# A change to a kernel

A Trainium2 kernel in raw Bass. Each change is traced through the code before it is run; then its result is given, and at the end why.

## The inputs

From the reference program:

~~~python
D_MODEL = 1024
BATCH = 1
SEQ = 256
DEPTH = 2
DEC_BATCH = 8
DEC_SEQ = 1
PAST_LEN = 2048
PAGE_SIZE = 128
D_MIX = 2 * D_MODEL
GROUP_W = D_MIX // 4
SSD_HEAD_DIM = 64
SSD_HEADS = GROUP_W // SSD_HEAD_DIM
SSD_GROUPS = 2
SSD_HPG = SSD_HEADS // SSD_GROUPS
SSD_STATE = 128
CONV_W = 4
SSD_CONV_CH = GROUP_W + 2 * SSD_GROUPS * SSD_STATE
ML_HEADS = 4
ML_HEAD_DIM = GROUP_W // ML_HEADS
MLA_HEADS = 4
MLA_NOPE = 128
MLA_ROPE = 64
MLA_V = GROUP_W // MLA_HEADS
Q_RANK = 3 * D_MODEL // 8
KV_RANK = D_MODEL // 4
ROPE_BASE = 10000.0
X_HEADS = 4
X_HEAD_DIM = GROUP_W // X_HEADS
MEM_LEN = 256
CHUNK = 128
Q_BLOCK = 128
EPS = 1e-6
IN_SIZES = (D_MIX, SSD_CONV_CH, SSD_HEADS, GROUP_W, ML_HEADS, ML_HEADS, GROUP_W, Q_RANK, KV_RANK, MLA_ROPE, GROUP_W)
D_IN = sum(IN_SIZES)
kernel_name = 'hymba_ssd_mlstm_mla_memory_decoder_step'
~~~

The reference program's inputs, by name, type and shape:

~~~text
x_prompt: float32 [1, 256, 1024]
x_sample: float32 [8, 1, 1024]
mem_prompt: float32 [1, 256, 1024]
cache_mla_latent: float32 [2, 160, 128, 256]
cache_mla_krope: float32 [2, 160, 128, 64]
cache_mem_k: float32 [2, 8, 256, 4, 128]
cache_mem_v: float32 [2, 8, 256, 4, 128]
state_ssm: float32 [2, 8, 8, 64, 128]
state_ssm_conv: float32 [2, 8, 3, 1024]
state_mlstm_C: float32 [2, 8, 4, 128, 128]
state_mlstm_n: float32 [2, 8, 4, 128]
state_mlstm_m: float32 [2, 8, 4]
state_mlstm_conv: float32 [2, 8, 3, 512]
page_table: int32 [8, 16]
norm_g: float32 [2, 1024]
w_in: float32 [2, 1024, 5328]
conv_a_w: float32 [2, 4, 1024]
conv_a_b: float32 [2, 1024]
dt_bias: float32 [2, 8]
a_log: float32 [2, 8]
d_skip: float32 [2, 8]
ssd_norm_g: float32 [2, 512]
conv_b_w: float32 [2, 4, 512]
conv_b_b: float32 [2, 512]
w_mq: float32 [2, 4, 128, 128]
w_mk: float32 [2, 4, 128, 128]
w_mv: float32 [2, 4, 128, 128]
b_i: float32 [2, 4]
b_f: float32 [2, 4]
ml_norm_g: float32 [2, 512]
q_norm_g: float32 [2, 384]
kv_norm_g: float32 [2, 256]
w_uq: float32 [2, 384, 4, 192]
w_uk: float32 [2, 256, 4, 128]
w_uv: float32 [2, 256, 4, 128]
qn_nope_g: float32 [2, 128]
qn_rope_g: float32 [2, 64]
kn_nope_g: float32 [2, 128]
kn_rope_g: float32 [2, 64]
mem_norm_g: float32 [2, 1024]
w_mem_k: float32 [2, 1024, 512]
w_mem_v: float32 [2, 1024, 512]
xk_norm_g: float32 [2, 128]
xq_norm_g: float32 [2, 128]
w_out: float32 [2, 2048, 1024]
final_norm_g: float32 [1024]
~~~

## The kernel

This version passes the check below. Parts that the changes do not touch are left out, as marked.

~~~python
import math
from contextlib import ExitStack
import numpy as np
import concourse.bass as bass
from concourse import mybir
from concourse.alu_op_type import AluOpType as ALU
F32 = mybir.dt.float32
ACT = mybir.ActivationFunctionType
LN_EXP = "natural_log_exp_and_others"
AXX = mybir.AxisListType.X
P = 128
DEPTH, D_MODEL, SEQ, NB = 2, 1024, 256, 8
T = SEQ + NB
# ... lines 14 to 16 left out
ROPE = 64
Q_TILES, KV_TILES = 3, 2
PAGES, PAGE, POOL = 16, 128, 160
# ... lines 20 to 22 left out
MLA_SCALE = (P + ROPE) ** -0.5
X_SCALE = P ** -0.5
K_SCALE = P ** -0.5
CONV, GATE, KR, CQ, CKV, XQ, OG, Z = 0, 12, 13, 14, 17, 19, 23, 27
IN_TILES = 43
CT = 12
OUT_TILES, MIX_TILES = 8, 16
NORMS = 8
IN_CHUNKS = (IN_TILES + 1) // 2
FILL = IN_TILES // 4
C_NORM, C_CW, C_CB, C_SSD, C_ML, C_Q, C_KV = 0, 8, 56, 68, 72, 76, 79
C_QNN, C_QNR, C_KNN, C_KNR, C_MEM, C_XK, C_XQ, C_D = 81, 82, 83, 84, 85, 93, 94, 95
C_FIN, C_DTB, C_ALOG, C_BI, C_BF, C_M0, C_N0, C_ST = 99, 107, 108, 109, 110, 111, 119, 151
N_PAR = C_ST + CT * 3 * NB
K_ID, K_ONE, K_MASK, K_TRI, K_ROT, K_COS, K_SIN, K_SEL, K_EXP, K_EPS = (
    0, 128, 392, 776, 1160, 1224, 1488, 1752, 2776, 3288)
N_CST = 3289
SLOT = 2048
CHUNKS = 38
R_MK, R_MV, R_UQ, R_MLQK, R_MLV, R_OUT = 22, 24, 26, 28, 29, 30
# ... lines 43 to 48 left out
    def __init__(self, sem, per_layer, before=0):
        self.sem, self.per_layer, self.before = sem, per_layer, before
    def __call__(self, l, n):
        return self.sem, l * self.per_layer + (n + self.before)
def build(nc, d):
    ctx = ExitStack()
    with ctx:
        def sb(name, shape, dt=F32):
            return ctx.enter_context(nc.sbuf_tensor(name, shape, dt))
        def sig(name, per_layer=1, before=0):
            return Signal(ctx.enter_context(nc.semaphore(name)), per_layer, before)
# ... lines 60 to 62 left out
        pt = sb("pt", [P, IN_TILES, T])
        xc = sb("xc", [P, CT, T])
# ... lines 65 to 67 left out
        kr = sb("kr", [P, 2, PAGES // 2, PAGE])
# ... lines 69 to 71 left out
        wsm = sb("wsm", [P, 2, 1024])
        wk = sb("wk", [P, 4, 260])
        par = sb("par", [P, N_PAR])
        gates = sb("gates", [SSD_HEADS, 9, T])
        softp = sb("softp", [SSD_HEADS, 2, T])
        QR = sb("QR", [ROPE, HEADS + 1, T])
# ... lines 78 to 84 left out
        gb = sb("gb", [P, 3, NB, 4])
# ... lines 86 to 90 left out
        ysa = sb("ysa", [P, NB, 4])
        ysb = sb("ysb", [P, NB, 4])
        ysd = sb("ysd", [P, NB, 4])
        pre = sb("pre", [P, 3, 32])
# ... lines 95 to 103 left out
        ps = ctx.enter_context(nc.psum_tensor("ps", [P, 8, 512], F32))
        ident = cst[:, K_ID:K_ID + P]
        ones = cst[:, K_ONE:K_ONE + P]
# ... lines 107 to 125 left out
        nsq = [t[:, 0:4 * T].rearrange("p (h t) -> p h t", h=4) for t in (scr, rows)]
# ... lines 127 to 135 left out
        asm = sm[:, 0, 0:32].rearrange("p (u i) -> p u i", u=4)
        ctxr = gates[0:4].rearrange("p a t -> p (a t)")[:, 0:NB * 256].rearrange("p (b n) -> p b n", b=NB)
        gdt, acum, wend, la, li, lf, gi, nmx, mT = (gates[:, i, :] for i in range(9))
        first = sig("first_loads")
# ... lines 140 to 146 stand in the diff
        g_raw, g_neg, g_log, g_scan, g_exp, g_wend, g_pe, g_out = (
            sig(f"gates_{x}") for x in ("raw", "neg", "log", "scan", "exp", "wend", "mm", "out"))
        conv_saved = sig("conv_saved", 16)
        m_sq, m_ss, m_rs = sig("mem_squares"), sig("mem_sums"), sig("mem_rstd")
        mem_ready = sig("mem_ready")
        n_in = sig("norm_in", 4)
        n_sq, n_ss, n_rs, n_out = (sig(f"norm_{x}", NORMS) for x in ("squares", "sums", "rstd", "out"))
# ... lines 154 to 166 left out
        lat_in = [sig("lat0_in", 16 * 32 * 4), sig("lat1_in", 16 * 32 * 4)]
# ... lines 168 to 170 left out
        q_in, cr_mm, cr_out = sig("query_in", NB), sig("context_by_feature"), sig("context_ready")
        t_mm, t_sb, pair_mm = sig("latT", 8 * NB), sig("latT_sb", 8 * NB, 1), sig("pair_mm", 8 * NB, 2)
        k_mm, k_sq, k_red = sig("key_mm", PAGES * NB), sig("key_squares", PAGES * NB, 2), sig("key_sums", PAGES * NB, 2)
        k_rs, mx_in, mx_all, s_sub = sig("key_rstd", NB), sig("max_in", NB, 2), sig("max_all", NB), sig("shifted", NB)
# ... lines 175 to 183 stand in the diff
        @block.sync
        def _(sp):
            sp.dma_start(cst[:, :], d["cst"]).then_inc(first.sem, 16)
            sp.dma_start(memn, d["memT"]).then_inc(first.sem, 16)
            sp.dma_start(xT[:, :, :], d["xT"]).then_inc(first.sem, 16)
            sp.dma_start(pages[:, :], d["pages"]).then_inc(first.sem, 16)
            sp.wait_ge(first.sem, 64)
            def one(name, i):
                return d[name][bass.ds(i, 1)].rearrange("o p n -> p (o n)")
# ... lines 193 to 205 stand in the diff
                sp.dma_start(states[:, u, 1, :], one("mlC", l * NB + b)).then_inc(st_in[u].sem, 16)
            def load_rows(l, b):
                if type(b) is not int or b:
                    sp.wait_ge(*memk_used(l, b))
                sp.dma_start(memk, one("memk", l * NB + b)).then_inc(mk_in.sem, 16)
                if type(b) is not int or b:
# ... lines 212 to 215 left out
            with sp.Fori(0, DEPTH) as l:
                sp.wait_ge(*layer_free(l, 0))
                sp.dma_start(par[:, :], one("par", l)).then_inc(par_in.sem, 16)
                sp.dma_start(memn, d["memT"]).then_inc(mem_in.sem, 16)
                small = one("wsm", l)
                sp.dma_start(wsm[:, :, :].rearrange("p a n -> p (a n)"), small[:, 1024:3072]).then_inc(wsm_in.sem, 16)
# ... lines 222 to 225 left out
                sp.dma_start(one("o_conv_old", l), par[:, C_ST:]).then_inc(saved.sem, 16)
# ... lines 227 to 231 left out
                sp.dma_start(one("o_mk", l), A1[:, 0:1024]).then_inc(kv_saved.sem, 16)
                sp.wait_ge(*mv_out(l, 1))
                sp.dma_start(one("o_mv", l), A1[:, 1024:2048]).then_inc(kv_saved.sem, 16)
# ... lines 235 to 238 left out
                sp.dma_start(one("o_kr", l), QR[:, HEADS, :]).then_inc(saved.sem, 16)
                sp.wait_ge(*g_scan(l, 1))
                sp.dma_start(one("o_m", l), mT[0:4, :]).then_inc(saved.sem, 16)
# ... lines 242 to 246 left out
                sp.dma_start(one("o_ssm", l), A1[:, 0:512]).then_inc(fin_saved.sem, 16)
                sp.dma_start(one("o_C", l), A1[:, 512:1024]).then_inc(fin_saved.sem, 16)
                sp.dma_start(one("o_n", l), A1[0:1, 1024:1536]).then_inc(fin_saved.sem, 16)
# ... lines 250 to 253 left out
                with sp.Fori(0, NB // 2 - 1) as i:
# ... lines 255 to 259 left out
                sp.dma_start(uT[:, 1024:2048], one("memv", l * NB + (NB - 1))).then_inc(mv_in.sem, 16)
                sp.wait_ge(*ns_in(l, 1))
                sp.dma_start(one("o_ns", l), par[:, C_N0:C_N0 + 32]).then_inc(saved.sem, 16)
                sp.wait_ge(*saved(l, 80))
                sp.wait_ge(*conv_saved(l, 16))
                sp.sem_inc(layer_free.sem, 1)
            sp.wait_ge(f_out.sem, 1)
            sp.dma_start(d["o_y"], u3).then_inc(y_saved.sem, 16)
# ... lines 268 to 287 stand in the diff
                        pool.wait_ge(*st_in[u](l, 32 * i + 32))
                        pool.wait_ge(*g_out(l, 1))
                        for s, factor in ((0, da[:, :, :]), (1, gb[:, 0])):
                            st = states[:, u, s, :].rearrange("p (h n) -> p h n", h=4)
# ... lines 292 to 294 left out
                        pool.wait_ge(*mx_in(l, b + 1))
                        nc.gpsimd.tensor_tensor(sm[:, u, 56:64], sm[:, u, 0:8], ones[:, 0:8], ALU.mult)
                        pool.drain()
                        nc.gpsimd.partition_all_reduce(sm[:, u, 8:16], sm[:, u, 56:64], P, bass.bass_isa.ReduceOp.max
# ... lines 299 to 305 stand in the diff
            def slot(l, n):
                pe.wait_ge(*slot_in[n % 2](l, 16 * (n // 2 + 1)))
                return ring[:, n % 2, :]
            def tile_mm(l, m, u, a, bank):
# ... lines 310 to 312 left out
                last.then_inc(pj_mm.sem, 1)
                return last
            def sums(l, k, bank, groups, width=T):
                pe.wait_ge(*n_sq(l, k + 1))
                for i, group in enumerate(groups):
                    for j, (n, t) in enumerate(group):
                        last = mm(ps[:, bank + i, 0:width], ones[0:n, :], t, start=j == 0, stop=j == len(group) - 1)
                last.then_inc(n_ss.sem, 1)
            def heads(k, n=P):
                return [[(n, nsq[k % 2][0:n, h, :])] for h in range(4)]
# ... lines 323 to 335 left out
            def masked(l, item):
                if item >= 2:
                    pe.wait_ge(*st_out(l, item - 1))
                k, q = (xc[:, 4 + item], xc[:, 6 + item]) if item < 2 else (mlk[:, item - 2], mlq[:, item - 2])
# ... lines 340 to 354 left out
            def recur(l, n):
# ... lines 356 to 363 left out
                else:
                    v = [vtok[:, m, (n - 8) * P:(n - 7) * P] for m in range(2)]
                    sets = [(ps[:, 2 + s % 2, 0:SEQ], v), (ps[:, 4 + s % 2, 0:SEQ], [ones, ones])]
# ... lines 367 to 370 left out
            def turn(l, b, u, g):
                pe.wait_ge(*t_sb(l, 8 * b + g))
                for q in range(2):
                    for c in range(2):
                        last = nc.tensor.transpose(ps[:, 0, (2 * q + c) * P:(2 * q + c + 1) * P],
                                                   latb[u][:, 2 * g + q, c * P:(c + 1) * P], ident)
                last.then_inc(t_mm.sem, 1)
            def keys(l, b, u, g):
# ... lines 379 to 381 left out
                for q in range(2):
                    j = 2 * g + q
                    pe.wait_ge(*k_sq(l, PAGES * b + (j - 1)))
                    at = 2 * u
                    for half in range(2):
                        for c in range(2):
                            last = mm(ps[:, 1 + 2 * (j % 2) + half, 0:258], latT[:, g % 2, q, c, :],
                                      wk[:, 2 * c + half, at:at + 258], start=c == 0, stop=c == 1)
                    last.then_inc(k_mm.sem, 1)
                mm(ps[:, 5 + u, 8 * g:8 * g + 8], kr[:, u, g, :],
                   qrs[:, bass.ds(b, 1), :].rearrange("p o h -> p (o h)"), start=True, stop=True).then_inc(pair_mm.sem, 1)
            def context(l, b, u):
# ... lines 394 to 396 left out
                at = 32 * u
                mm(ps[:, 7, at:at + 8], ones, sm[:, u, 16:24], start=True, stop=True)
                for j in range(PAGES):
                    mm(ps[0:4, 7, 128:384], prob[:, u, j, :], latb[u][:, j, :], start=j == 0, stop=j == PAGES - 1)
                for h in range(HEADS):
                    for m in range(2):
                        last = mm(ps[:, 7, at + 16 + h:at + 17 + h], memv[:, m, h * P:(h + 1) * P],
                                  probx[:, u, m, h:h + 1], start=m == 0, stop=m == 1)
                last.then_inc(cx_mm.sem, 1)
            def sample(l, b, u, before):
                if before is not None:
                    pe.wait_ge(*mx_in(l, b - 1))
                pe.wait_ge(*q_in(l, b + 1))
                turn(l, b, u, 0)
                for g in range(8):
# ... lines 412 to 418 stand in the diff
            for k in range(KT):
                last = mm(ps[:, 0, 0:MEM], ones, pt[:, k, 0:MEM], start=k == 0, stop=k == KT - 1)
            last.then_inc(m_ss.sem, 1)
            pe.wait_ge(m_rs.sem, 1)
            with pe.Fori(0, DEPTH) as l:
                pe.wait_ge(*layer_free(l, 0))
                pe.wait_ge(*x_sq(l, 1))
                for k in range(KT):
                    last = mm(ps[:, 4, 0:T], ones, u3[:, k, :], start=k == 0, stop=k == KT - 1)
                last.then_inc(x_ss.sem, 1)
                with pe.Fori(0, FILL) as i:
                    for u in range(2):
                        pe.wait_ge(*u_ready(l, 1))
                        pe.wait_ge(*slot_in[u](l, 16 * i + 16))
# ... lines 433 to 446 stand in the diff
                for c in range(2):
                    w = slot(l, R_MK + c).rearrange("p (h k m) -> p h k m", h=2, k=KT)
                    for h in range(2):
                        for k in range(KT):
                            last = mm(ps[:, 2 * c + h, 0:MEM], w[:, h, k, :], memn[:, k, :], start=k == 0, stop=k == KT - 1)
                    last.then_inc(slot_free.sem, 1)
                    if c == 0:
                        sums(l, 0, 4, [[(P, nsq[0][:, i, :]) for i in range(3)], [(P, nsq[1][:, i, :]) for i in range(2)],
                                       [(ROPE, nsq[0][0:ROPE, 3, :])]])
                pe.drain().then_inc(n_in.sem, 1)
                pe.wait_ge(*n_rs(l, 1))
                for c in range(2):
                    w = slot(l, R_MV + c).rearrange("p (k n) -> p k n", k=4)
# ... lines 460 to 463 left out
                    last.then_inc(slot_free.sem, 1)
                    if c == 0:
                        sums(l, 1, 4, [[(P, nsq[1][:, 2 * i:2 * i + 2, 0:MEM])] for i in range(2)], 2 * MEM)
# ... lines 467 to 469 left out
                for m in range(2):
                    t = slice(m * P, (m + 1) * P)
                    for at, k, row in ((0, 8, acum), (8, 8, gdt), (16, 8, wend), (24, 4, gi), (28, 4, lf)):
                        mm(ps[:, 4, 32 * m + at:32 * m + at + k], row[0:k, t], ident[0:k, 0:k], start=True, stop=True)
# ... lines 474 to 481 left out
                sums(l, 2, 0, heads(2))
                pe.wait_ge(*g_out(l, 1))
                pe.wait_ge(*mv_out(l, 1))
                for h in range(HEADS):
                    w = slot(l, R_UQ + h // 2)[:, 0:1152].rearrange("p (h k m) -> p h k m", h=2, k=Q_TILES)
# ... lines 487 to 490 left out
                sums(l, 3, 0, heads(3))
                pe.wait_ge(*n_rs(l, 4))
                for h in range(HEADS):
                    w = ring[:, h // 2, 0:1152].rearrange("p (h k m) -> p h k m", h=2, k=Q_TILES)
                    for k in range(Q_TILES):
                        last = mm(ps[0:ROPE, h, 0:T], w[:, h % 2, k, P:P + ROPE], pt[:, CQ + k, :],
                                  start=k == 0, stop=k == Q_TILES - 1)
                last.then_inc(n_in.sem, 1)
                pe.drain().then_inc(slot_free.sem, 2)
                pe.wait_ge(*n_out(l, 4))
                sums(l, 4, 4, heads(4, ROPE))
# ... lines 502 to 509 left out
                sums(l, 5, 0, heads(5))
                pe.wait_ge(*n_out(l, 6))
                for m in range(2):
                    for c in range(2):
                        last = mm(ps[:, 5 + m, :], pt[:, CKV + c, m * P:(m + 1) * P], wsm[:, 0, c * 512:(c + 1) * 512],
                                  start=c == 0, stop=c == 1)
                last.then_inc(lv_mm.sem, 1)
                for h in range(HEADS + 1):
                    last = mm(ps[0:ROPE, h, 0:T], cst[0:ROPE, K_ROT:K_ROT + ROPE], QR[:, h, :], start=True, stop=True)
# ... lines 519 to 523 left out
                for h in range(8):
# ... lines 525 to 527 left out
                    for m in range(2):
                        for q in range(2):
                            last = nc.tensor.transpose(ps[:, 2 + h % 2, m * 256 + q * P:m * 256 + (q + 1) * P],
                                                       att[:, h % 4, q, m * P:(m + 1) * P], ident)
# ... lines 532 to 543 left out
                for h in range(HEADS):
                    for c in range(2):
                        at = (c * 4 + h) * NB
                        mm(ps[:, 6, at:at + NB], wsm[:, 1, h * 256 + c * P:h * 256 + (c + 1) * P],
                           pre[:, 0, h * NB:(h + 1) * NB], start=True, stop=True)
                mm(ps[:, 6, 64:96], ones, pre[:, 1, :], start=True, stop=False)
                mm(ps[:, 6, 64:96], ones[0:ROPE, :], pre[0:ROPE, 2, :], start=False, stop=True).then_inc(pre_mm.sem, 1)
                for h in range(HEADS):
                    last = mm(ps[0:NB, 7, h * P:(h + 1) * P], pt[:, XQ + h, SEQ:T], ident, start=True, stop=True)
                last.then_inc(pre_mm.sem, 1)
                wq = slot(l, R_MLQK)[:, 0:1024].rearrange("p (a h m) -> p a h m", a=2, h=4)
# ... lines 555 to 557 left out
                for h in range(HEADS):
                    last = mm(ps[:, h, 0:T], wq[:, 0, h, :], xc[:, 8 + h, :], start=True, stop=True)
                last.then_inc(tok_mm.sem, 1)
                pe.wait_ge(*tok_act(l, 1))
                for h in range(HEADS):
                    last = mm(ps[:, h, 0:T], wq[:, 1, h, :], xc[:, 8 + h, :], start=True, stop=True)
                last.then_inc(tok_mm.sem, 1)
                for m in range(2):
                    for h in range(HEADS):
                        last = mm(ps[:, 4 + m, h * P:(h + 1) * P], xc[:, 8 + h, m * P:(m + 1) * P], wq[:, 1, h, :],
                                  start=True, stop=True)
                last.then_inc(tok_mm.sem, 1)
                pe.drain().then_inc(slot_free.sem, 1)
# ... lines 571 to 577 left out
                for m in range(2):
                    for h in range(4):
                        last = nc.tensor.transpose(ps[:, 2 + m, h * P:(h + 1) * P], xc[:, h, m * P:(m + 1) * P], ident)
# ... lines 581 to 583 left out
                for m in range(2):
                    for h in range(2):
                        last = nc.tensor.transpose(ps[:, 4, m * 256 + h * P:m * 256 + (h + 1) * P],
                                                   xc[:, 4 + h, m * P:(m + 1) * P], ident)
# ... lines 588 to 591 left out
                pe.drain().then_inc(slot_free.sem, 1)
                pe.wait_ge(*tok_dve(l, 2))
                for bank, tiles in ((0, xc[:, 4:8, :]), (1, mlk), (2, mlq)):
                    for h in range(4):
                        last = mm(ps[0:NB, bank, h * P:(h + 1) * P], tiles[:, h, SEQ:T], ident, start=True, stop=True)
# ... lines 597 to 627 left out
                pe.wait_ge(*lat_in[0](l, 512))
                sample(l, 0, 0, None)
                with pe.Fori(0, NB // 2 - 1) as i:
                    for u in (1, 0):
                        pe.wait_ge(*lat_in[u](l, 512 * i + (512 if u else 1024)))
                        b = 2 * i + (1 if u else 2)
# ... lines 634 to 656 stand in the diff
                        pe.wait_ge(*slot_in[c](l, 16 * i + 16 * (R_OUT // 2 + 1)))
                        pe.wait_ge(*o_out(l, 2 * i + (c - 1)))
                        w = ring[:, c, :].rearrange("p (k m) -> p k m", k=MIX_TILES)
# ... lines 660 to 666 stand in the diff
                last = mm(ps[:, 4, 0:T], ones, u3[:, k, :], start=k == 0, stop=k == KT - 1)
            last.then_inc(f_ss.sem, 1)
        @block.scalar
        def _(act):
# ... lines 671 to 675 left out
            def squares(l, k, parts):
                if k:
                    act.wait_ge(*n_ss(l, max(k - 1, 1)))
                for i, (rows_, first_tile, src, n) in enumerate(parts):
                    tiles, width = src.shape[1], src.shape[2]
                    last = fn(nsq[k % 2 if k else i % 2][0:rows_, first_tile:first_tile + tiles, 0:width],
# ... lines 682 to 694 left out
            def copy_pair(l, b, g):
                act.wait_ge(*t_mm(l, 8 * b + (g + 1)))
                act.wait_ge(*pair_mm(l, 8 * b + (g - 1)))
# ... lines 698 to 720 left out
            def sample(l, b, u, before):
                copy_pair(l, b, 0)
                if before is not None:
                    save_states(l, before, 1 - u)
                    key_roots(l, before, 1 - u)
                for g in range(8):
# ... lines 727 to 730 left out
                    if g == 1 and before is not None:
                        exps(l, before, 1 - u)
            nc.scalar.preload_act_table_set(LN_EXP)
            act.sem_inc(pj_act.sem, 2)
            act.sem_inc(t_sb.sem, 1)
            act.sem_inc(k_sq.sem, 2)
            act.wait_ge(m_ss.sem, 1)
            root(rsm[:, :], ps[:, 0, 0:MEM], 1.0 / D_MODEL).then_inc(m_rs.sem, 1)
            with act.Fori(0, DEPTH) as l:
# ... lines 740 to 742 left out
                with act.Fori(0, FILL) as i:
                    for u in range(2):
                        act.wait_ge(*pj_mm(l, 4 * i + (2 * u + 1)))
                        fn(pt[:, bass.ds(4 * i + 2 * u, 1), :].rearrange("p o t -> p (o t)"), ps[:, 2 * u, 0:T], ACT.Copy
                           ).then_inc(pj_act.sem, 1)
                for m in (40, 42):
                    act.wait_ge(*pj_mm(l, m + 1))
# ... lines 750 to 752 left out
                squares(l, 0, ((P, 0, pt[:, CQ:CQ + 3, :], 3 * P), (P, 0, pt[:, CKV:CKV + 2, :], 2 * P),
                               (ROPE, 3, pt[0:ROPE, KR:KR + 1, :], ROPE)))
# ... lines 755 to 758 left out
                for c in range(CT):
                    last = fn(xc[:, c, 0:SEQ], pt[:, c, 0:SEQ], ACT.Identity, bias=par[:, C_CB + c:C_CB + c + 1],
                              scale=par[:, C_CW + 3 * CT + c:C_CW + 3 * CT + c + 1])
# ... lines 762 to 765 left out
                fn(gsmall[:, 32:33], par[0:8, C_ALOG:C_ALOG + 1], ACT.Exp)
# ... lines 767 to 770 left out
                fn(pt[:, Z:Z + 16, :], pt[:, Z:Z + 16, :], ACT.Silu)
                fn(pt[:, OG:OG + 4, :], pt[:, OG:OG + 4, :], ACT.Sigmoid).then_inc(z_ready.sem, 1)
# ... lines 773 to 787 left out
                for k, n, at, to in ((3, P, 4, 0), (4, ROPE, 0, 4), (5, P, 4, 0)):
                    act.wait_ge(*n_in(l, k - 1))
                    squares(l, k, ((n, 0, ps[0:n, at:at + 4, 0:T], n),))
# ... lines 791 to 803 left out
                fn(xc[:, :, :], xc[:, :, :], ACT.Silu).then_inc(xc_ready.sem, 1)
# ... lines 805 to 834 left out
                act.wait_ge(*a_ready(l, 1))
# ... lines 836 to 847 left out
        def _(dve):
            tt, ts, stt = nc.vector.tensor_tensor, nc.vector.tensor_scalar, nc.vector.scalar_tensor_tensor
# ... lines 850 to 852 left out
            def over(ap, n, axis=2):
                v = ap.unsqueeze(axis)
                shape = list(v.shape)
                shape[axis] = n
                return v.broadcast_to(shape)
# ... lines 858 to 867 left out
            def rec_out(l, n):
# ... lines 869 to 875 left out
                else:
# ... lines 877 to 885 left out
                    tt(xc[:, 8 + h, 0:SEQ], ps[:, 2 + h % 2, 0:SEQ], e, ALU.mult).then_inc(ry_out.sem, 1)
# ... lines 887 to 920 left out
            def softmax_max(l, b, u):
                dve.wait_ge(*k_rs(l, b + 1))
                dve.wait_ge(*pair_mm(l, 8 * b + 8))
# ... lines 924 to 931 left out
            def softmax_shift(l, b, u):
                dve.wait_ge(*mx_all(l, b + 1))
                tt(sm[:, u, 8:12], sm[:, u, 8:12], at_b(scur, b), ALU.max)
                dve.drain()
                tt(prob[:, u], prob[:, u], over(sm[:, u, 8:12], PAGES, 1), ALU.subtract)
                tt(probx[:, u], sx[:, u], over(sm[:, u, 12:16], 2, 1), ALU.subtract)
                tt(sm[:, u, 24:28], at_b(scur, b), sm[:, u, 8:12], ALU.subtract).then_inc(s_sub.sem, 1)
            def softmax_sum(l, b, u):
                dve.wait_ge(*p_exp(l, b + 1))
                red(sm[:, u, 16:20], prob[:, u].rearrange("p j h -> p h j"), AXX, ALU.add)
                red(sm[:, u, 20:24], probx[:, u].rearrange("p m h -> p h m"), AXX, ALU.add).then_inc(p_sum.sem, 1)
            def context_out(l, b, u):
                dve.wait_ge(*cx_mm(l, b + 1))
                at = 32 * u
# ... lines 946 to 951 left out
                tt(at_b(ysd, b), ps[:, 7, at + 16:at + 20], sm[:, u, 36:40], ALU.mult).then_inc(cx_out.sem, 1)
# ... lines 953 to 977 left out
            dve.sem_inc(layer_free.sem, 4)
            dve.sem_inc(pj_dve.sem, 2)
            dve.sem_inc(k_red.sem, 2)
            dve.sem_inc(mx_in.sem, 2)
            dve.sem_inc(cx_out.sem, 2)
            dve.sem_inc(o_out.sem, 2)
            for u in range(2):
                dve.sem_inc(st_saved[u].sem, 32)
# ... lines 986 to 989 left out
            with dve.Fori(0, DEPTH) as l:
# ... lines 991 to 1001 left out
                with dve.Fori(0, FILL) as i:
                    for u in range(2):
                        dve.wait_ge(*pj_mm(l, 4 * i + (2 * u + 2)))
                        copy(pt[:, bass.ds(4 * i + (2 * u + 1), 1), :].rearrange("p o t -> p (o t)"), ps[:, 2 * u + 1, 0:T]
                             ).then_inc(pj_dve.sem, 1)
                dve.wait_ge(*pj_mm(l, 42))
# ... lines 1008 to 1016 left out
                stt(softp[0:4, 1, :], lf[0:4, :], -1.0, lf[0:4, :], ALU.mult, ALU.min).then_inc(g_neg.sem, 1)
# ... lines 1018 to 1040 left out
                scan(mT[0:4, 0:SEQ], one8[0:4], lf[0:4, 0:SEQ], 0.0, ALU.mult, ALU.add)
                tt(lf[0:4, SEQ:T], lf[0:4, SEQ:T], par[0:4, C_M0:C_M0 + NB], ALU.add)
# ... lines 1043 to 1051 left out
                tt(mT[0:4, 0:SEQ], mT[0:4, 0:SEQ], nmx[0:4, 0:SEQ], ALU.add)
# ... lines 1053 to 1058 left out
                stt(mkT, ps[:, 0:4, 0:MEM], col(C_XK), nrs[:, :, 0:MEM], ALU.mult, ALU.mult).then_inc(n_out.sem, 1)
# ... lines 1060 to 1064 left out
                copy(gb[:, :, :, :].rearrange("p k b h -> p h k b"), bank[:, 128:224].rearrange("p (h k b) -> p h k b", h=4, k=3)
# ... lines 1066 to 1068 left out
                now = xc[:, :, SEQ:T]
                t = dtmp[:, 0:96].rearrange("p (c b) -> p c b", b=NB)
                old = par[:, C_ST:].rearrange("p (c j b) -> p j c b", j=3, b=NB)
                tt(now, pt[:, 0:CT, SEQ:T], over(par[:, C_CW + 3 * CT:C_CW + 4 * CT], NB), ALU.mult)
                dve.drain()
                tt(now, now, over(par[:, C_CB:C_CB + CT], NB), ALU.add)
                for j in range(3):
                    tt(t, old[:, j], over(par[:, C_CW + j * CT:C_CW + (j + 1) * CT], NB), ALU.mult)
                    dve.drain()
                    last = tt(now, now, t, ALU.add)
# ... lines 1079 to 1082 left out
                stt(pt[:, XQ:XQ + 4, :], pt[:, XQ:XQ + 4, :], col(C_XQ), nrs, ALU.mult, ALU.mult).then_inc(n_out.sem, 1)
                dve.wait_ge(*conv_saved(l, 16))
                for k, dst, g, n, at in ((3, qn, C_QNN, P, 4), (4, QR[:, 0:4, :], C_QNR, ROPE, 0), (5, kn, C_KNN, P, 4)):
                    dve.wait_ge(*n_rs(l, k + 1))
                    stt(dst, ps[0:n, at:at + 4, 0:T], col(g, n), nrs[0:n], ALU.mult, ALU.mult).then_inc(n_out.sem, 1)
                dve.wait_ge(*r_mm(l, 1))
                t = scr[0:ROPE, 0:5 * T].rearrange("p (h t) -> p h t", h=5)
                cos, sin = (over(cst[0:ROPE, i:i + T], 5, 1) for i in (K_COS, K_SIN))
                tt(t, ps[0:ROPE, 0:5, 0:T], sin, ALU.mult)
                tt(QR[:, :, :], QR[:, :, :], cos, ALU.mult)
                dve.drain()
                tt(QR[:, :, :], QR[:, :, :], t, ALU.add).then_inc(r_out.sem, 1)
                dve.drain()
                def att_max(h):
# ... lines 1097 to 1100 left out
                    for q in range(2):
# ... lines 1102 to 1104 left out
                        else:
                            m = cst[:, K_MASK + P * (1 - q):K_MASK + P * (1 - q) + 256]
                            stt(dst, src, MLA_SCALE, m, ALU.mult, ALU.add)
                    dve.drain()
                    red(asm[:, h % 4, 0:2], att[:, h % 4], AXX, ALU.max, negate=True).then_inc(s_max.sem, 1)
                def att_out(h):
                    dve.wait_ge(*s_y(l, h + 1))
                    z = pt[:, Z + 12 + h if h < 4 else Z + 8 + h - 4, 0:SEQ]
# ... lines 1113 to 1116 left out
                for h in range(8):
                    dve.wait_ge(*s_exp(l, h + 1))
                    nc.vector.reciprocal(asm[:, h % 4, 4:6], asm[:, h % 4, 2:4])
                    dve.drain()
                    tt(att[:, h % 4], att[:, h % 4], over(asm[:, h % 4, 4:6], 256), ALU.mult).then_inc(s_p.sem, 1)
# ... lines 1122 to 1126 left out
                s8 = lambda i, n=P: pre[0:n, i, :].rearrange("p (h b) -> p h b", h=4)
                ts(s8(0), qn[:, :, SEQ:T], col(C_KNN), None, ALU.mult)
                tt(s8(1), qn[:, :, SEQ:T], kn[:, :, SEQ:T], ALU.mult)
                tt(s8(2, ROPE), QR[:, 0:4, SEQ:T], over(QR[:, HEADS, SEQ:T], 4, 1), ALU.mult).then_inc(pre_in.sem, 1)
                for half in range(2):
                    copy(qrs[ROPE * half:ROPE * (half + 1), :, 4 * half:4 * half + 4].rearrange("p b h -> p h b"),
# ... lines 1133 to 1143 left out
                tt(dtx[:, :, :], dtx[:, :, :], xc[:, 0:4, SEQ:T].rearrange("p q b -> p b q"), ALU.mult)
# ... lines 1145 to 1149 left out
                for m in range(2):
                    v = ps[:, 2 + m, :].rearrange("p (h n) -> p h n", h=8)
                    tt(x8(xtok, m), v, over(cols[:, m, 8:16], SSD_W), ALU.mult)
                    last = tt(x8(xw, m), v, over(cols[:, m, 16:24], SSD_W), ALU.mult)
                last.then_inc(tok_dve.sem, 1)
                dve.wait_ge(*tok_mm(l, 7))
                tt(wv[:, :, :].rearrange("p b h -> p h b"), ps[:, 7, 0:32].rearrange("p (h b) -> p h b", h=4),
                   gb[:, 1].rearrange("p b h -> p h b"), ALU.mult).then_inc(tok_dve.sem, 1)
                dve.drain()
                for m in range(2):
                    last = tt(vw[:, m, :].rearrange("p (h n) -> p h n", h=4), vtok[:, m, :].rearrange("p (h n) -> p h n", h=4),
                              over(cols[:, m, 28:32], P), ALU.mult)
# ... lines 1162 to 1181 left out
                sample(l, 0, 0, None)
                with dve.Fori(0, NB // 2 - 1) as i:
                    for u in (1, 0):
                        b = 2 * i + (1 if u else 2)
# ... lines 1186 to 1230 stand in the diff
                last.then_inc(n_out.sem, 1)
                dve.wait_ge(*n_rs(l, 8))
# ... lines 1233 to 1239 stand in the diff
                        dve.wait_ge(*o_mm(l, 2 * i + (c + 1)))
                        x = xT[:, bass.ds(2 * i + c, 1), :].rearrange("p o t -> p (o t)")
                        tt(x, ps[:, c, 0:T], x, ALU.add).then_inc(o_out.sem, 1)
                dve.drain().then_inc(layer_free.sem, 1)
            tt(u3, xT[:, :, :], xT[:, :, :], ALU.mult).then_inc(f_sq.sem, 1)
            dve.wait_ge(f_rs.sem, 1)
            for k in range(KT):
                last = stt(u3[:, k, :], xT[:, k, :], col(C_FIN + k), nrs[:, 0, :], ALU.mult, ALU.mult)
            last.then_inc(f_out.sem, 1)
INS = dict(
    cst=(P, N_CST), xT=(P, KT, T), memT=(P, KT, MEM), pages=(1, DEPTH * NB * PAGES),
    par=(DEPTH, P, N_PAR), wsm=(DEPTH, P, 3072), weights=(DEPTH * CHUNKS, P, SLOT),
    lat=(DEPTH * POOL, P, 256), krope=(DEPTH * POOL, ROPE, P),
    memk=(DEPTH * NB, P, 1024), memv=(DEPTH * NB, P, 1024),
    ssm=(DEPTH * NB, P, 512), mlC=(DEPTH * NB, P, 512))
OUTS = dict(
    o_y=(P, KT, T), o_lat=(DEPTH, P, 2, T), o_kr=(DEPTH, ROPE, T), o_mk=(DEPTH, P, 1024), o_mv=(DEPTH, P, 1024),
# ... lines 1257 to 1259 left out
def constants():
# ... lines 1261 to 1270 left out
    half = ROPE // 2
    for k in range(half):
        c[half + k, K_ROT + k] = -1.0
        c[k, K_ROT + half + k] = 1.0
    pos = np.concatenate([np.arange(SEQ), np.full(NB, PAGES * PAGE)]).astype(np.float32)
    inv = (np.float32(10000.0) ** (-np.arange(half, dtype=np.float32) * np.float32(2.0) / np.float32(ROPE))).astype(np.float32)
    ang = (inv[:, None] * pos[None]).astype(np.float32)
    c[0:ROPE, K_COS:K_COS + T] = np.tile(np.cos(ang), (2, 1))
    c[0:ROPE, K_SIN:K_SIN + T] = np.tile(np.sin(ang), (2, 1))
# ... lines 1280 to 1284 left out
def lay_in(x):
# ... lines 1286 to 1310 left out
    d["par"] = np.concatenate(
# ... lines 1312 to 1319 left out
    d["wsm"] = np.concatenate([uk, uv, ukT], -1)
# ... lines 1321 to 1325 left out
    krp = np.concatenate([krp, np.zeros((L, D_MODEL, P - ROPE), np.float32)], -1)
# ... lines 1327 to 1334 left out
    out = x["w_out"].reshape(L, MIX_TILES, P, OUT_TILES, P).transpose(0, 3, 2, 1, 4)
    weights = np.zeros((L, CHUNKS, P, SLOT), np.float32)
    first = 0
    for part, chunks in ((w_in, IN_CHUNKS), (mk, 2), (mv, 2), (uq, 2), (ml, 2), (out, OUT_TILES)):
# ... lines 1339 to 1341 left out
    d["weights"] = weights.reshape(L * CHUNKS, P, SLOT)
    d["lat"] = x["cache_mla_latent"].reshape(-1, P, 256)
    d["krope"] = x["cache_mla_krope"].reshape(-1, P, ROPE).swapaxes(1, 2)
# ... lines 1345 to 1387 left out
~~~

## The check

Each version is built for the chip and then run in the instruction-level simulator with its race detector on. The run must end, and the outputs must be finite and agree with the reference within bounds. A version can fail by a data race, a semaphore race, a deadlock, NaN or inf, wrong values, a read of memory that it has not written, or a refusal by the build. The simulator fills memory that was never written with NaN and refuses most reads of bytes that still belong to an earlier tile.

## Change 1, to the kernel above

~~~diff
--- before.py
+++ after.py
@@ -140,7 +140,7 @@
         layer_free = sig("layer_free", 4, 4)
         par_in, wsm_in, mem_in = sig("par_in", 16), sig("wsm_in", 32), sig("mem_in", 16)
         slot_in = [sig("slot0_in", 16 * CHUNKS // 2), sig("slot1_in", 16 * CHUNKS // 2)]
-        slot_free = sig("slot_free", CHUNKS, 2)
+        slot_free = sig("slot_free", 8)
         x_sq, x_ss, x_rs, u_ready = sig("x_squares"), sig("x_sums"), sig("x_rstd"), sig("u_ready")
         pj_mm, pj_act, pj_dve = sig("proj_mm", IN_TILES), sig("proj_act", 22, 2), sig("proj_dve", 21, 2)
         conv_a, conv_d, xc_ready, z_ready = sig("conv_tap3"), sig("conv_done"), sig("xc_ready"), sig("z_ready")
@@ -175,9 +175,9 @@
         p_exp, p_sum, cx_mm, cx_out = sig("probs", NB), sig("prob_sums", NB), sig("context", NB, 2), sig("context_out", NB, 2)
         rows_used, memk_used, decayed, st_new = (
             sig("rows_used", NB), sig("memk_used", NB), sig("decayed", NB), sig("state_new", NB))
-        ns_in, uv_mm, a_ready = sig("nstate_in"), sig("uv_mm"), sig("sample_out")
+        ns_in, nq_mm, uv_mm, a_ready = sig("nstate_in"), sig("nstate_q"), sig("uv_mm"), sig("sample_out")
         mixed = sig("mixed")
-        o_mm, o_out = sig("out_mm", OUT_TILES), sig("out_add", OUT_TILES, 2)
+        o_mm, o_out = sig("out_mm", OUT_TILES, 2), sig("out_add", OUT_TILES, 2)
         saved, kv_saved = sig("saved", 16 * 5), sig("memory_saved", 32)
         f_sq, f_ss, f_rs, f_out, y_saved = sig("fin_sq"), sig("fin_ss"), sig("fin_rs"), sig("fin_norm"), sig("y_saved")
         block = ctx.enter_context(nc.Block())
@@ -193,13 +193,16 @@
             def load_pages(l, b, u):
                 places = [sp.value_load(pages[0:1, bass.ds(l * (NB * PAGES) + (b * PAGES + j), 1)],
                                         min_val=0, max_val=DEPTH * POOL - 1) for j in range(PAGES)]
+                if type(b) is not int or b:
+                    sp.wait_ge(*pair_mm(l, 8 * (b - 1)))
+                for j, page in enumerate(places):
+                    half = ROPE * (j // 8)
+                    sp.dma_start(kr[half:half + ROPE, u, j % 8, :], one("krope", page)).then_inc(lat_in[u].sem, 16)
                 sp.wait_ge(*cx_mm(l, b - 1))
                 if type(b) is not int or b:
                     sp.dma_start(uT[:, 1024:2048], one("memv", l * NB + (b - 1))).then_inc(mv_in.sem, 16)
                 for j, page in enumerate(places):
                     sp.dma_start(latb[u][:, j, :], one("lat", page)).then_inc(lat_in[u].sem, 16)
-                    half = ROPE * (j // 8)
-                    sp.dma_start(kr[half:half + ROPE, u, j % 8, :], one("krope", page)).then_inc(lat_in[u].sem, 16)
             def load_states(l, b, u, k):
                 sp.wait_ge(*st_saved[u](l, 32 * k))
                 sp.dma_start(states[:, u, 0, :], one("ssm", l * NB + b)).then_inc(st_in[u].sem, 16)
@@ -268,20 +271,26 @@
             sp.wait_ge(y_saved.sem, 16)
         @block.gpsimd
         def _(pool):
-            def chunk(l, n, u, wide=2048):
-                pool.wait_ge(*slot_free(l, n - 1))
+            def chunk(l, n, u, free, wide=2048):
+                pool.wait_ge(*free)
                 weights = d["weights"][bass.ds(pool.snap(CHUNKS * l + n), 1)].rearrange("o p n -> p (o n)")
                 pool.dma_start(ring[:, u, 0:wide], weights[:, 0:wide]).then_inc(slot_in[u].sem, 16)
             with pool.Fori(0, DEPTH) as l:
-                with pool.Fori(0, R_UQ // 2) as i:
+                for u in range(2):
+                    chunk(l, u, u, o_mm(l, u - 1))
+                with pool.Fori(1, R_MK // 2) as i:
                     for u in range(2):
-                        chunk(l, 2 * i + u, u)
+                        chunk(l, 2 * i + u, u, pj_mm(l, 4 * i + (2 * u - 2)))
                 for u in range(2):
-                    chunk(l, R_UQ + u, u, 1152)
+                    chunk(l, R_MK + u, u, pj_mm(l, IN_TILES - 1 + u))
                 for u in range(2):
-                    chunk(l, R_MLQK + u, u, 1024)
+                    chunk(l, R_MV + u, u, slot_free(l, 1 + u))
                 for u in range(2):
-                    chunk(l, R_OUT + u, u)
+                    chunk(l, R_UQ + u, u, slot_free(l, 3 + u), 1152)
+                for u in range(2):
+                    chunk(l, R_MLQK + u, u, slot_free(l, 5 + u), 1024)
+                for u in range(2):
+                    chunk(l, R_OUT + u, u, slot_free(l, 7 + u))
                 with pool.Fori(0, NB // 2) as i:
                     for u in range(2):
                         b = 2 * i + u
@@ -299,7 +308,7 @@
                                                        ).then_inc(mx_all.sem, 1)
                 with pool.Fori(1, OUT_TILES // 2) as i:
                     for c in range(2):
-                        chunk(l, 2 * i + (R_OUT + c), c)
+                        chunk(l, 2 * i + (R_OUT + c), c, o_mm(l, 2 * i + (c - 1)))
         @block.tensor
         def _(pe):
             mm = nc.tensor.matmul
@@ -412,7 +421,7 @@
                     keys(l, b, u, g)
                     if g == 2 and before is not None:
                         context(l, before, 1 - u)
-            pe.sem_inc(slot_free.sem, 2)
+            pe.sem_inc(o_mm.sem, 2)
             pe.sem_inc(pair_mm.sem, 2)
             pe.sem_inc(cx_mm.sem, 2)
             pe.wait_ge(m_sq.sem, 1)
@@ -433,14 +442,11 @@
                         for a in range(2):
                             pe.wait_ge(*(pj_dve if a else pj_act)(l, 2 * i + (u - 1)))
                             tile_mm(l, None, u, a, 2 * u + a)
-                        pe.drain().then_inc(slot_free.sem, 1)
                 for m in range(4 * FILL, IN_TILES):
                     if m % 2 == 0:
                         slot(l, m // 2)
                     pe.wait_ge(*(pj_dve if m % 2 else pj_act)(l, m // 2 - 1))
                     tile_mm(l, m, (m // 2) % 2, m % 2, m % 4)
-                    if m % 2 or m == IN_TILES - 1:
-                        pe.drain().then_inc(slot_free.sem, 1)
                 pe.wait_ge(*mem_ready(l, 1))
                 pe.wait_ge(*pj_act(l, 22))
                 pe.wait_ge(*pj_dve(l, 21))
@@ -634,23 +640,23 @@
                         sample(l, b, u, b - 1)
                 pe.wait_ge(*lat_in[1](l, 2048))
                 sample(l, NB - 1, 1, NB - 2)
+                pe.wait_ge(*ns_in(l, 1))
+                mm(ps[:, 0, 0:32], ones, pre[:, 0, :], start=True, stop=True).then_inc(nq_mm.sem, 1)
                 context(l, NB - 1, 1)
-                pe.wait_ge(*ns_in(l, 1))
-                mm(ps[:, 0, 0:32], ones, pre[:, 0, :], start=True, stop=True)
+                sums(l, 6, 4, [[(P, nsq[0][:, 2 * i + j, :]) for j in range(2)] for i in range(2)])
+                sums(l, 7, 0, heads(7))
                 pe.wait_ge(*cx_out(l, NB))
                 for c in range(2):
                     for b in range(NB):
                         at = (c * NB + b) * 4
-                        last = mm(ps[:, 2, at:at + 4], ctxr[:, b, c * P:(c + 1) * P], ident[0:4, 0:4], start=True, stop=True)
+                        last = mm(ps[:, 6, at:at + 4], ctxr[:, b, c * P:(c + 1) * P], ident[0:4, 0:4], start=True, stop=True)
                 last.then_inc(cr_mm.sem, 1)
                 pe.wait_ge(*cr_out(l, 1))
                 for h in range(HEADS):
                     for c in range(2):
-                        last = mm(ps[:, 1, h * NB:(h + 1) * NB], wsm[:, 0, c * 512 + h * P:c * 512 + (h + 1) * P],
+                        last = mm(ps[:, 6, 64 + h * NB:64 + (h + 1) * NB], wsm[:, 0, c * 512 + h * P:c * 512 + (h + 1) * P],
                                   ctxall[:, c, h, :], start=c == 0, stop=c == 1)
                 last.then_inc(uv_mm.sem, 1)
-                sums(l, 6, 4, [[(P, nsq[0][:, 2 * i + j, :]) for j in range(2)] for i in range(2)])
-                sums(l, 7, 0, heads(7))
                 with pe.Fori(0, OUT_TILES // 2) as i:
                     for c in range(2):
                         pe.wait_ge(*mixed(l, 1))
@@ -660,7 +666,6 @@
                         for k in range(MIX_TILES):
                             last = mm(ps[:, c, 0:T], w[:, k, :], pt[:, Z + k, :], start=k == 0, stop=k == MIX_TILES - 1)
                         last.then_inc(o_mm.sem, 1)
-                        pe.drain().then_inc(slot_free.sem, 1)
                 pe.drain().then_inc(layer_free.sem, 1)
             pe.wait_ge(f_sq.sem, 1)
             for k in range(KT):
@@ -1186,45 +1191,44 @@
                         sample(l, b, u, b - 1)
                 sample(l, NB - 1, 1, NB - 2, more=False)
                 softmax_max(l, NB - 1, 1)
-                softmax_shift(l, NB - 1, 1)
-                softmax_sum(l, NB - 1, 1)
                 n0 = par[:, C_N0:C_N0 + 32].rearrange("p (h b) -> p h b", h=4)
                 by = lambda ap: ap.rearrange("p b h -> p h b")
                 tt(n0, n0, by(gb[:, 0]), ALU.mult)
                 tt(s8(1), mlk[:, :, SEQ:T], by(gb[:, 1]), ALU.mult)
+                softmax_shift(l, NB - 1, 1)
                 dve.drain()
                 tt(n0, n0, s8(1), ALU.add)
                 dve.drain()
                 tt(s8(0), n0, mlq[:, :, SEQ:T], ALU.mult).then_inc(ns_in.sem, 1)
+                softmax_sum(l, NB - 1, 1)
+                tt(xc[:, 0:4, SEQ:T], xc[:, 0:4, SEQ:T], over(par[:, C_D:C_D + 4], NB), ALU.mult)
+                dve.drain()
+                tt(xc[:, 0:4, SEQ:T], xc[:, 0:4, SEQ:T], by(ysa[:, :, :]), ALU.add)
+                dve.wait_ge(*nq_mm(l, 1))
+                den = ps[:, 0, 0:32].rearrange("p (h b) -> p h b", h=4)
+                stt(s8(1), den, -1.0, by(gb[:, 2]), ALU.mult, ALU.max)
+                dve.drain()
+                tt(s8(1), den, s8(1), ALU.max)
+                dve.drain()
+                nc.vector.reciprocal(s8(1), s8(1))
+                dve.drain()
+                tt(xc[:, 8:12, SEQ:T], by(ysb[:, :, :]), s8(1), ALU.mult)
+                tt(xc[:, 0:4, :], xc[:, 0:4, :], pt[:, Z:Z + 4, :], ALU.mult)
+                dve.drain()
+                tt(xc[:, 8:12, :], xc[:, 8:12, :], pt[:, OG:OG + 4, :], ALU.mult).then_inc(a_ready.sem, 1)
                 context_out(l, NB - 1, 1)
-                dve.wait_ge(*cr_mm(l, 1))
+                dve.drain()
+                z = pt[:, Z + 12:Z + 16, SEQ:T]
+                tt(z, by(ysd[:, :, :]), z, ALU.mult)
                 nc.vector.reciprocal(dens[:, :, :], dens[:, :, :])
                 t = dtmp[:, 0:64].rearrange("p (c b h) -> p c b h", c=2, b=NB)
                 tt(t, pt[:, CKV:CKV + 2, SEQ:T].unsqueeze(3).broadcast_to([P, 2, NB, 4]), over(owns[:, :, :], 2, 1), ALU.mult)
                 dve.drain()
-                tt(t, ps[:, 2, 0:64].rearrange("p (c b h) -> p c b h", c=2, b=NB), t, ALU.add)
+                dve.wait_ge(*cr_mm(l, 1))
+                tt(t, ps[:, 6, 0:64].rearrange("p (c b h) -> p c b h", c=2, b=NB), t, ALU.add)
                 dve.drain()
                 tt(ctxall[:, :, :, :].rearrange("p c h b -> p c b h"), t, over(dens[:, :, :], 2, 1), ALU.mult
                    ).then_inc(cr_out.sem, 1)
-                dve.wait_ge(*uv_mm(l, 1))
-                den = ps[:, 0, 0:32].rearrange("p (h b) -> p h b", h=4)
-                stt(s8(1), den, -1.0, by(gb[:, 2]), ALU.mult, ALU.max)
-                dve.drain()
-                tt(s8(1), den, s8(1), ALU.max)
-                dve.drain()
-                nc.vector.reciprocal(s8(1), s8(1))
-                dve.drain()
-                tt(xc[:, 8:12, SEQ:T], by(ysb[:, :, :]), s8(1), ALU.mult)
-                z = pt[:, Z + 8:Z + 12, SEQ:T]
-                tt(z, ps[:, 1, 0:32].rearrange("p (h b) -> p h b", h=4), z, ALU.mult)
-                z = pt[:, Z + 12:Z + 16, SEQ:T]
-                tt(z, by(ysd[:, :, :]), z, ALU.mult)
-                tt(xc[:, 0:4, SEQ:T], xc[:, 0:4, SEQ:T], over(par[:, C_D:C_D + 4], NB), ALU.mult)
-                dve.drain()
-                tt(xc[:, 0:4, SEQ:T], xc[:, 0:4, SEQ:T], by(ysa[:, :, :]), ALU.add)
-                dve.drain()
-                tt(xc[:, 0:4, :], xc[:, 0:4, :], pt[:, Z:Z + 4, :], ALU.mult)
-                tt(xc[:, 8:12, :], xc[:, 8:12, :], pt[:, OG:OG + 4, :], ALU.mult).then_inc(a_ready.sem, 1)
                 dve.wait_ge(*n_rs(l, 7))
                 for c in range(4):
                     last = stt(pt[:, Z + c, :], xc[:, c, :], col(C_SSD + c), nrs[:, c // 2, :], ALU.mult, ALU.mult)
@@ -1233,7 +1237,10 @@
                 for c in range(4):
                     stt(xc[:, 8 + c, :], xc[:, 8 + c, :], col(C_ML + c), nrs_ml[:, c, :], ALU.mult, ALU.mult)
                 dve.drain()
-                tt(pt[:, Z + 4:Z + 8, :], pt[:, Z + 4:Z + 8, :], xc[:, 8:12, :], ALU.mult).then_inc(mixed.sem, 1)
+                tt(pt[:, Z + 4:Z + 8, :], pt[:, Z + 4:Z + 8, :], xc[:, 8:12, :], ALU.mult)
+                dve.wait_ge(*uv_mm(l, 1))
+                z = pt[:, Z + 8:Z + 12, SEQ:T]
+                tt(z, ps[:, 6, 64:96].rearrange("p (h b) -> p h b", h=4), z, ALU.mult).then_inc(mixed.sem, 1)
                 dve.sem_inc(n_out.sem, 1)
                 with dve.Fori(0, OUT_TILES // 2) as i:
                     for c in range(2):
~~~

### Trace

**Step 1. The hunks.**
- `slot_free` goes from 38 per layer with 2 before to 8 per layer with 0 before.
- `nq_mm` is a new semaphore, and `o_mm` gets 2 before.
- `load_pages` sends the `kr` loads ahead of the `cx_mm` wait, behind a `pair_mm` wait.
- `chunk` takes its wait as an argument: `o_mm`, `pj_mm` or `slot_free`.
- PE loses the slot drains of the input and output projections and seeds `o_mm`.
- PE tail: the bank 0 matmul moves before `context`, `sums` 6 and 7 move before the context transposes, and two results move to bank 6.
- DVE tail: the den work and `a_ready` move before `context_out`, and the `uv_mm` wait moves to the end.

**Step 2. Do the `slot_free` counts fit?** The printed increments left per layer are MK 2, MV 2, UQ 2 and the two drains at MLQK and MLV, so 8. With the removed 22 + 8 this was 38, which matches the old constant. MV waits 1 and 2 (MK chunks read), UQ 3 and 4, MLQK/MLV 5 and 6, and OUT 7 and 8. Each names the previous owner of its slot. Layer 1 adds 8.

**Step 3. Input chunks.** Chunk 2i+u may load once chunk 2i+u-2 is read. That chunk holds tiles up to 4i+2u-3, a count of 4i+2u-2, and the wait is `4 * i + (2 * u - 2)`.
- i=1: waits 2 and 4, for tiles 0-1 and 2-3.
- i=5: waits 18 and 20.
- i=10: chunks 20 and 21 wait 38 and 40.
- Chunk 22 waits 42 (tiles 40 and 41), and chunk 23 waits 43 (tile 42, the only one in chunk 21).

The increment sits on a matmul instead of a drain. The Trainium skill's TensorE page states that matmuls start and complete in program order, so the last matmul covers the earlier reads of the slot.

**Step 4. Output chunks and `o_mm`.** The seed is 2. Layer 0 chunks 0 and 1 wait 1 and 2, which the seed meets. Layer 1 waits 9 and 10, reached after output tiles 6 and 7, the last users of slots 0 and 1. Chunk 32 (i=1, c=0) waits `o_mm(l, 1)` with 2 before. Is that one tile too many or too few? `2 * i + (c - 1)` is 1, so the value is 8l+3, the seed plus one tile: tile 0 has been read. Chunk 37 has n=6, so tile 5 is done. DVE waits `2 * i + (c + 1)` through the same signal and so gets the offset too. Steps 2 to 4 agree for each slot, and `slot_in` increments keep the same order.

**Step 5. `kr` loads.** `pair_mm(l, 8 * (b - 1))` is 64l + 8(b-1) + 2.
- b=2: 64l+10, the seed plus eight pairs of sample 0, the last reader of `kr[:, 0]`.
- b=7: all pairs through sample 5, slot 1.
- b=1: 64l+2, the whole previous layer.
- b=0 has no wait, yet layer l-1's sample 6 read `kr[:, 0]`. SP has passed `layer_free(l, 0)` = 4l+4, and PE drains before its share of that count, so the read is over.

Could early `kr` increments satisfy a wait for older pages? PE passes `lat_in[u]` for sample b-2 with its full 512 before that sample's pairs. The new increments come after it, and the next wait needs all 32 loads. No printed line shows another waiter on `lat_in`. Pairs of b-2 come before context of b-2 on PE and need nothing from load b, so the new wait adds no cycle.

**Step 6. `nq_mm`.** PE waits `ns_in`, which DVE sends after `softmax_shift` of sample 7. That needs `mx_all` from Pool and `k_rs` from ACT, fed by matmuls already issued. PE is not needed in between. `softmax_sum` follows `ns_in`, and PE's context for sample 7 follows `nq_mm`, so no cycle appears. Bank 0 was last read by ACT's copy of `turn` 7; `keys` for g=7 consumes that copy (its wait lines are left out). The write to `pre[:, 0, :]` is complete when `ns_in` fires. DVE then rewrites only `pre[:, 1]`.

**Step 7. DVE before `a_ready`.** `n0` and `s8(1)` are written, the drains inside and after `softmax_shift` follow, then they are added, drained and multiplied. `xc[:, 0:4, SEQ:T]` times D, a drain, plus `ysa`, then several drains come before the Z product. `xc[:, 8:12, SEQ:T]` is drained before the OG product. The writers of `ysa` and `ysb` are left out; the old code had no cross-engine wait aimed at them either, which proves nothing by itself, though the names fit the DVE sample body.

**Step 8. Deadlock in the reordered tail?** DVE sends `a_ready`, then waits `cx_mm(l, 8)`. PE reaches `context` before `sums` 6, so this is met. DVE then waits `cr_mm`, with PE first passing `n_sq` 7 and 8. ACT needs `a_ready`, and `squares` 7 waits only `n_ss(l, 6)`, already given. An ACT wait on `n_out(l, 7)` before `squares` 7 would close a loop, but ACT's lines 836-847 are left out. Separate `nrs` and `nrs_ml`, and separate banks 4-5 and 0-3, let both norms be open together. PE then waits `cr_out`, which DVE sends without waiting for roots. `uv_mm` follows, and DVE waits for it after both `n_rs`. No printed cycle.

**Step 9. PSUM.** `sums` 6 writes banks 4 and 5. Their earlier readers (key squares, pairs of sample 6) precede `a_ready` on DVE or `n_sq` on ACT. `sums` 7 overwrites bank 0, whose den reads end before `a_ready`. Bank 6 held sample 7's pairs, read in `softmax_max`; the new writes come after `cx_out(l, NB)`. Columns 0:64 are read before `cr_out`, and columns 64:96 are written after it. Each region is its own start group, with c=0 and c=1 adjacent per head, so the bank-wide clearing the Trainium skill's PSUM page describes breaks no open sum. Output matmuls in banks 0 and 1 wait for `mixed`, after both `n_rs`.

**Step 10. Earlier `a_ready` and shared SBUF.** ACT now writes `nsq`, in `scr` and `rows`, while PE reads `prob`, `latb`, `memv` and `probx` and DVE uses `dtmp`, `dens` and `ctxall`. `memv` lies in `uT`. Where `dtmp`, `ctxall` and `nrs_ml` lie is left out. The printed names show no overlap, but an alias would be a race.

**Step 11. `mixed`.** It now rides on the Z+8 product. The Z+4 product precedes it on DVE, a strict FIFO queue, and Z+12 was drained. `dens` is read only after a drain following `context_out`.

**Step 12. Weighing.** No printed line yields a fault. The riskiest new access is ACT's squares beside the context tail, open only through hidden aliases. Among printed lines it is the unguarded `kr` load at b=0, closed by `sp.wait_ge(*layer_free(l, 0))`. The forecast is a pass, with a data race as the remaining risk.

Verdict before the run: it passes the check (chance of passing: 79 in 100).

### Result

The version passed the check.

## Why change 1 passed

A near version failed with a data race:

~~~text
RaceCondition: Single-core race (core 0)
READ(ysd) without proper synchronization with prior op WRITE(ysd) which is DVE instruction #614, but this READ is only synchronized with DVE instructions through #613.
Prior Instruction I-6403 : DVE TensorTensor out=[dt.float32@ysd_set+28:[[32, 128], [1, 4]]] in=[dt.float32@ps_set+3632:[[4096, 128], [1, 4]], dt.float32@sm_set+100:[[128, 128], [1, 4]]] op=AluOpType.mult  update:S[context_out]++1
Current Instruction I-6404 : DVE TensorTensor out=[dt.float32@pt_set+10552:[[11352, 128], [264, 4], [1, 8]]] in=[dt.float32@ysd_set:[[32, 128], [1, 4], [4, 8]], dt.float32@pt_set+10552:[[11352, 128], [264, 4], [1, 8]]] op=AluOpType.mult 
~~~

From that version to this one:

~~~diff
--- before.py
+++ after.py
@@ -1218,4 +1218,5 @@
                 tt(xc[:, 8:12, :], xc[:, 8:12, :], pt[:, OG:OG + 4, :], ALU.mult).then_inc(a_ready.sem, 1)
                 context_out(l, NB - 1, 1)
+                dve.drain()
                 z = pt[:, Z + 12:Z + 16, SEQ:T]
                 tt(z, by(ysd[:, :, :]), z, ALU.mult)
~~~

The weak place is the end of `context_out(l, NB - 1, 1)`. Its last instruction writes sample 7's part of `ysd`. Next on the same engine stands `tt(z, by(ysd[:, :, :]), z, ALU.mult)`, which reads all of `ysd`. The `dve.drain()` between them keeps it right.

The near version lacks only that drain. Its message names the pair: the write at `ysd_set+28` (7 × 4, so b = 7), DVE #614, and a reader synchronized only through #613. The reader's output `pt_set+10552` is (Z + 12) × 264 + 256, the `z` of that line.

The original kernel needed no drain there. `dve.wait_ge(*cr_mm(l, 1))` followed `context_out`, and PE sends `cr_mm` only after `pe.wait_ge(*cx_out(l, NB))`, which the `ysd` write completes. The change moves the product ahead of that wait.

The rule comes from the message. The Trainium skill's VectorE page agrees: the pipeline flush does not make a same-engine read after a write safe. It measured stale reads on trn2 for consecutive DVE ops with no semaphore. This pair on a chip: not run.

The trace in hindsight. The forecast was right, but no step follows `ysd` from its write in `context_out` to the new reader. Step 11 comes nearest: "`dens` is read only after a drain following `context_out`". That is the right drain with another buffer. Step 12 ranks other accesses as riskiest. 

Recounted: 8 and 38 for `slot_free`; 38, 40, 42 and 43 for `pj_mm`; 9, 10 and 8l+3 for `o_mm`; 64l+10 for `pair_mm`. All hold.

Steps 6, 7, 8 and 10 rested in part on left-out lines. The pass settles, for the simulator, step 8's doubt about an ACT wait on `n_out` and step 10's about aliases with `scr` and `rows`.

To carry over. When a Vector read moves ahead of a cross-engine wait, check whether that wait also ordered it behind the same engine's latest write of those bytes. If so, look for a drain or semaphore between the two now.
